# A change to a kernel

A Trainium2 kernel in raw Bass. Each change is traced through the code before it is run; then its result is given, and at the end why.

## The inputs

From the reference program:

~~~python
D_MODEL = 2048
BATCH = 1
SEQ = 256
DEPTH = 1
N_META = 16
BLOCK = 128
PAD = BLOCK - N_META
EPS = 1e-6
NEG = -1e30
FOX_HEADS = 8
FOX_HEAD_DIM = D_MODEL // 16
FOX_WIDTH = FOX_HEADS * FOX_HEAD_DIM
CONV_CH = D_MODEL // 2
CONV_K = 3
GLA_HEADS = 4
GLA_DK = D_MODEL // 16
GLA_DV = D_MODEL // 8
GLA_RANK = 16
GLA_TAU = 16.0
D_FF = D_MODEL * 11 // 4
MLP_CONV_K = 3
SPLIT_SIZES = (FOX_WIDTH, FOX_WIDTH, FOX_WIDTH, FOX_HEADS,
               CONV_CH, CONV_CH, CONV_CH,
               GLA_HEADS * GLA_DK, GLA_HEADS * GLA_DK, GLA_HEADS * GLA_DV, GLA_HEADS * GLA_DV, GLA_RANK,
               D_MODEL, D_MODEL, D_MODEL)
N_IN = sum(SPLIT_SIZES)
SPLIT_POINTS = tuple(sum(SPLIT_SIZES[:i + 1]) for i in range(len(SPLIT_SIZES) - 1))
FOX_F_START = 3 * FOX_WIDTH
kernel_name = 'hybrid_fox_shortconv_gla_block'
_drawn_inputs = setup_inputs
def setup_inputs(seed: int = 0) -> dict:
    key = jax.random.key(seed)
    ks = jax.random.split(key, 20)
    def nrm(k, shape, scale):
        return jax.random.normal(k, shape, jnp.float32) * scale
    w_in = nrm(ks[3], (DEPTH, D_MODEL, N_IN), D_MODEL ** -0.5)
    w_in = w_in.at[:, :, FOX_F_START:FOX_F_START + FOX_HEADS].multiply(0.1)
    return {
        'x': nrm(ks[0], (BATCH, SEQ, D_MODEL), 1.0),
        'meta_tokens': nrm(ks[1], (N_META, D_MODEL), 1.0),
        'norm1_g': 1.0 + nrm(ks[2], (DEPTH, D_MODEL), 0.1),
        'w_in': w_in,
        'fox_b_f': 3.0 + nrm(ks[4], (DEPTH, FOX_HEADS), 0.1),
        'gate_b': nrm(ks[5], (DEPTH, 3 * D_MODEL), 0.01),
        'conv_w': nrm(ks[6], (DEPTH, CONV_K, CONV_CH), CONV_K ** -0.5),
        'gla_w_g2': nrm(ks[7], (DEPTH, GLA_RANK, GLA_HEADS * GLA_DK), GLA_RANK ** -0.5),
        'gla_b_g': nrm(ks[8], (DEPTH, GLA_HEADS * GLA_DK), 0.1),
        'gla_norm_g': 1.0 + nrm(ks[9], (DEPTH, GLA_HEADS * GLA_DV), 0.1),
        'w_a_o': nrm(ks[10], (DEPTH, FOX_WIDTH, D_MODEL), FOX_WIDTH ** -0.5),
        'w_b_o': nrm(ks[11], (DEPTH, CONV_CH, D_MODEL), CONV_CH ** -0.5),
        'w_c_o': nrm(ks[12], (DEPTH, GLA_HEADS * GLA_DV, D_MODEL), (GLA_HEADS * GLA_DV) ** -0.5),
        'w_o': nrm(ks[13], (DEPTH, D_MODEL, D_MODEL), D_MODEL ** -0.5),
        'norm2_g': 1.0 + nrm(ks[14], (DEPTH, D_MODEL), 0.1),
        'w_up': nrm(ks[15], (DEPTH, D_MODEL, 2 * D_FF), D_MODEL ** -0.5),
        'mlp_conv_w': nrm(ks[16], (DEPTH, MLP_CONV_K, 2 * D_FF), MLP_CONV_K ** -0.5),
        'w_down': nrm(ks[17], (DEPTH, D_FF, D_MODEL), D_FF ** -0.5),
        'final_norm_g': 1.0 + nrm(ks[18], (D_MODEL,), 0.1),
    }
def setup_inputs(seed=0):
    import zlib
    import numpy as np
    out = dict(_drawn_inputs(seed))
    spreads = {}
    factors = {'fox_b_f': 50.656, 'gate_b': 24.155, 'gla_b_g': 4.522}
    for name, (base, spread) in spreads.items():
        noise = np.random.default_rng([zlib.crc32(name.encode()), seed]).standard_normal(out[name].shape)
        drawn = base * np.exp(spread * noise) if base else spread * noise
        out[name] = __import__('jax').numpy.asarray(drawn.astype(out[name].dtype))
    for name, factor in factors.items():
        out[name] = (out[name] * factor).astype(out[name].dtype)
    return out
~~~

## The kernel

This version passes the check below. Parts that the changes do not touch are left out, as marked.

~~~python
from contextlib import ExitStack
import concourse.bass as bass
from concourse import mybir
ALU = mybir.AluOpType
ACT = mybir.ActivationFunctionType
F32 = mybir.dt.float32
F32R = mybir.dt.float32r
AX_X = mybir.AxisListType.X
P = 128
EPS = 1e-6
NEG = -1e30
SLOTS = 4
# ... lines 13 to 17 left out
    def __init__(self, prev, trips, segments, double=()):
        self.trips, self.n = trips, sum(segments)
        self.parts = [2 if m in double else 1 for m in range(len(segments))]
        self.base = prev.base + prev.trips * prev.n if prev else SLOTS
# ... lines 22 to 40 left out
def hybrid_layer(nc, x, meta_tokens, norm1_g, w_in, fox_b_f, gate_b, conv_w, gla_w_g2, gla_b_g,
# ... lines 42 to 44 left out
    META = meta_tokens.shape[0]
    T = META + SEQ
    KT = D // P
    FH = fox_b_f.shape[1]
    CONV_K, CH = conv_w.shape[1:]
    FW = w_a_o.shape[1]
    RANK, GK = gla_w_g2.shape[1:]
    GH = GK // P
    GV = w_c_o.shape[1]
    DFF = w_down.shape[1]
    FT = DFF // P
    BKT = FW // P
    Q0 = META - (CONV_K - 1)
    NQ = T - Q0
    QM = META - Q0
# ... lines 60 to 82 left out
    BR = Phase(None, GH, [4] * 9, double=(3,))
# ... lines 84 to 92 left out
    NCV = CONV_K * CH // P
# ... lines 94 to 97 left out
    with ExitStack() as ctx:
        def sem(name):
            return ctx.enter_context(nc.semaphore(name))
        keep = ExitStack()
        def sb(name, shape, dt=F32, scope=None):
            return (scope or keep).enter_context(nc.sbuf_tensor(name, shape, dt))
        ps = ctx.enter_context(nc.psum_tensor("ps", [P, 8, 512], F32))
        AUX = [ps[:, 4 + b, :] for b in range(4)]
# ... lines 106 to 111 left out
        hT = sb("hT", [P, KT, T])
        par = sb("par", [P, 2 * KT + 3 * KT + 8 + GH])
        cvw = sb("cvw", [P, CONV_K, CH // P])
# ... lines 115 to 121 stand in the diff
        newt = sb("newt", [P, T])
        rinv = newt
        rstd = sb("rstd", [P, T])
# ... lines 125 to 129 left out
        bf = sb("bf", [FH, 1])
# ... lines 131 to 144 left out
        fmin = sb("fmin", [FH, T], F32, pro)
        flog = sb("flog", [FH, T], F32, pro)
# ... lines 147 to 152 left out
        br_out = ExitStack()
        bo_h = sb("bo_h", [P, 3, BKT, NQ], F32R, br_out)
        bo_l = sb("bo_l", [P, 3, BKT, NQ], F32R, br_out)
# ... lines 156 to 165 stand in the diff
        fv = sb("fv", [P, 2, T], F32, brt)
        fk = sb("fk", [P, 2, T], F32, brt)
# ... lines 168 to 174 stand in the diff
        psum_row = sb("psum_row", [P, 2, 3], F32, brt)
        pinv = sb("pinv", [P, 2, 3], F32, brt)
        gates = ExitStack()
# ... lines 178 to 184 stand in the diff
        kdtok0 = sb("kdtok0", [META, P], F32, brt)
        gvt = sb("gvt", [P, 2, DV], F32, brt)
        gvt0 = sb("gvt0", [META, DV], F32, brt)
        att = sb("att", [P, T], F32, brt)
        state = sb("state", [P, 2, DV], F32, brt)
        cc, ch = fv[:, :, 0:NC], fk[:, :, 0:NC]
# ... lines 191 to 195 left out
        ql = sb("ql", [P, LV, T], F32, early)
        kl = sb("kl", [P, LV, T], F32, early)
        lprod = kl[:].rearrange("p l t -> p (l t)")[:, 0:NA + NB]
# ... lines 199 to 206 stand in the diff
        brt.close()
        gtt = ExitStack()
        mix_h = sb("mix_h", [P, KT, NQ], F32R, gtt)
# ... lines 210 to 224 left out
        NG = D // DCOLS
# ... lines 226 to 243 left out
        const_set, mask_step = sem("const_set"), sem("mask_step")
# ... lines 245 to 252 left out
        z_ps, z_abs, z_min, z_exp, z_log, f_log = (sem(n) for n in ("z_ps", "z_abs", "z_min", "z_exp", "z_log", "f_log"))
        gate_ready = sem("gate_ready")
        b_ready = sem("b_ready")
        c_ready, ctok_ps, ctok_copied = sem("c_ready"), sem("ctok_ps"), sem("ctok_copied")
# ... lines 257 to 259 left out
        kd_ready, off_ready, tri_ready, qe_ready = sem("kd_ready"), sem("off_ready"), sem("tri_ready"), sem("qe_ready")
        kd_ps, kdtok_ready, gv_ps, gvt_ready = sem("kd_ps"), sem("kdtok_ready"), sem("gv_ps"), sem("gvt_ready")
        off_ps, tri_ps, st0_ps, st1_ps = sem("off_ps"), sem("tri_ps"), sem("st0_ps"), sem("st1_ps")
# ... lines 263 to 269 stand in the diff
        h2_hi, h2_lo, h2_squared, h2sq_sum = (sem(n) for n in ("h2_hi", "h2_lo", "h2_squared", "h2sq_sum"))
        r2_ps, r2_step, r2_inv, r2_root = sem("r2_ps"), sem("r2_step"), sem("r2_inv"), sem("r2_root")
        gate_conv, gate_silu, act_full, act_hi, act_lo = (sem(n) for n in ("gate_conv", "gate_silu", "act_full", "act_hi_ok", "act_lo_ok"))
# ... lines 273 to 294 left out
        def _(sp):
# ... lines 296 to 313 left out
            for i in range(BR.trips):
                for p_, col in enumerate((SC_C, SC_H, SC_B)):
                    branch_panels(i, p_, col)
                    if i + p_ == 0:
                        for at, src, rows in ((N2, norm2_g[0], KT),
                                              (GB, gate_b[0], 3 * KT), (GN, gla_norm_g[0], 8), (BG, gla_b_g[0], GH)):
                            sp.dma_start(prow[at:at + rows, 0, :], src.rearrange("(a b) -> a b", b=P)).then_inc(par_in, 16)
# ... lines 321 to 326 left out
                for q in range(4):
                    sp.wait_ge(lo_ready, BR.before(i, 12 + q))
# ... lines 329 to 348 left out
            for i in range(DN.trips):
                for q in range(DN.n):
# ... lines 351 to 357 left out
                    if i == 0 and q == SLOTS:
                        sp.wait_ge(set_free[1], DN_SET[1])
                        sp.dma_start(gf[:].rearrange("p g n -> p (g n)"), final_norm_g.partition_broadcast(P)).then_inc(gf_in, 16)
            for n, (g, b) in enumerate(((0, 0), (1, 0), (NG - 1, 0), (0, 1), (NG - 1, 1))):
# ... lines 362 to 365 left out
        def _(pool):
            nc.gpsimd.memset(ident[:], 0.0).then_inc(const_set, 1)
            pool.wait_ge(const_set, 1)
            nc.gpsimd.affine_select(out=ident[:], in_=ident[:], compare_op=ALU.not_equal, fill=1.0, base=0,
                                    pattern=[[-1, P]], channel_multiplier=1).then_inc(const_set, 1)
# ... lines 371 to 384 stand in the diff
                     (blocks(blockd[:, META:T], 2, SB), P // SB, SB, SB)]
            for level, at in ((32, 0), (16, NA), (8, NA + 2 * P)):
                right = blocks(lmask[:, at:at + 2 * P], 2, 2 * level)[:, :, :, level:]
# ... lines 388 to 390 left out
            for n, (view, count, step, keys) in enumerate(masks):
# ... lines 392 to 394 left out
                nc.gpsimd.affine_select(out=view, in_=view, compare_op=ALU.is_ge, fill=0.0, base=0,
                                        pattern=[[0, chunks_], [-step, count], [0, width]], channel_multiplier=1).then_inc(mask_step, 1)
                pool.wait_ge(mask_step, 3 * n + 2)
                nc.gpsimd.affine_select(out=view, in_=view, compare_op=ALU.is_ge, fill=0.0, base=keys - 1,
                                        pattern=[[0, chunks_], [step, count], [0, width]], channel_multiplier=-1).then_inc(mask_step, 1)
            pool.wait_ge(narrow_zero, 2)
            pool.wait_ge(landed[2], 16)
            nc.gpsimd.dma_start(nw[:, :, 0:FH], wi[:, FOX_F:FOX_F + FH].rearrange("(k p) n -> p k n", p=P)).then_inc(narrow_in, 16)
            nc.gpsimd.dma_start(nw[:, :, FH:FH + RANK],
                                wi[:, GLA_LR:GLA_LR + RANK].rearrange("(k p) n -> p k n", p=P)).then_inc(narrow_in, 16)
            for j in range(4):
                nc.gpsimd.dma_start(wg2[NWC * j + FH:NWC * j + FH + RANK, :], gla_w_g2[0]).then_inc(wg2_in, 16)
# ... lines 407 to 412 stand in the diff
                nc.gpsimd.tensor_tensor(ybuf[:, g], ybuf[:, g], gf[:, g].unsqueeze(1).broadcast_to([P, 2, DCOLS]),
                                        ALU.mult).then_inc(y_gained, 1)
        @block.scalar
        def _(act):
            def round_panel(ph, i, q):
# ... lines 418 to 420 left out
                nc.scalar.copy(hi[:, s, :], raw[:, s, :]).then_inc(hi_ready, 1)
# ... lines 422 to 424 left out
            act.wait_ge(const_set, 3)
            nc.scalar.activation(warm[:], ones[:, 0:1], ACT.Sqrt)
            act.wait_ge(g1_ps, 1)
            nc.scalar.copy(g1[:], ps[:, 2, 0:KT]).then_inc(g1_ok, 1)
# ... lines 429 to 452 left out
            def first_branch(q):
# ... lines 454 to 465 left out
                if q == 7:
                    act.wait_ge(small_in, 16)
                    act.wait_ge(z_min, 1)
# ... lines 469 to 473 left out
                    ins.then_inc(z_abs, 1)
                if q == 8:
                    act.wait_ge(f_abs, 1)
                    nc.scalar.activation(flog[:], flog[:], ACT.Exp, scale=-1.0)
                    act.wait_ge(z_abs, 1)
                    nc.scalar.activation(lall[:], lall[:], ACT.Exp, scale=-1.0).then_inc(z_exp, 1)
                if q == 9:
                    act.wait_ge(z_exp, 1)
                    nc.scalar.activation(flog[:], flog[:], ACT.Ln, bias=ones[0:FH, 0:1]).then_inc(f_log, 1)
                    nc.scalar.activation(lall[:], lall[:], ACT.Ln, bias=ones[:, 0:1]).then_inc(z_log, 1)
            def mixers(i, q):
# ... lines 485 to 501 left out
                if q == 8:
                    act.wait_ge(kd_ps, i + 1)
                    nc.scalar.copy(kdtok0[:], AUX[0][0:META, 0:P])
                    nc.scalar.copy(kdtok[:], AUX[0][:, P:2 * P]).then_inc(kdtok_ready, 1)
                if q == 11:
                    act.wait_ge(gv_ps, i + 1)
                    nc.scalar.copy(gvt[:].rearrange("p c v -> p (c v)"), AUX[2][:, 0:2 * DV])
                    nc.scalar.copy(gvt0[:], AUX[3][0:META, 0:DV]).then_inc(gvt_ready, 1)
                if q == 13:
                    act.wait_ge(st0_ps, i + 1)
                    nc.scalar.copy(state[:, 0, :], AUX[3][:, 0:DV]).then_inc(st0_ready, 1)
                if q == 15:
                    act.wait_ge(go_ps, i + 1)
                    nc.scalar.activation(osq[:], ps[:, 5:8:2, Q0:T], ACT.Square)
                    for e in range(2):
                        ins = nc.scalar.activation(on[:, e, :], AUX[1 + 2 * e][:, Q0:T], ACT.Copy,
                                                   scale=par[:, bass.ds(i * 2 + (GN + e), 1)])
                    ins.then_inc(go_copied, 1)
                if q == 17:
                    act.wait_ge(vt_ps, i + 1)
                    nc.scalar.copy(vtok[:].rearrange("p c h d -> p (c h d)"), AUX[2])
                    nc.scalar.copy(vtok0[:].rearrange("p h d -> p (h d)"), AUX[1][0:META, 0:2 * P]).then_inc(vtok_ready, 1)
# ... lines 524 to 533 stand in the diff
                    for rows, a, b, t in ((P, 0, T, 0), (P, T, T + META + P, 1), (QM, T + META + P, 432, 2)):
                        ins = nc.scalar.activation(sc[0:rows, h, a:b], sc[0:rows, h, a:b], ACT.Exp,
                                                   bias=nmax[0:rows, h, t:t + 1], accum_out=psum_row[0:rows, h, t:t + 1])
                    ins.then_inc(p_exp, 1)
# ... lines 538 to 555 stand in the diff
                    if i + q > 0:
                        round_panel(BR, i, q + LOOK)
                    if i == 0 and q < SCQ:
# ... lines 559 to 563 left out
                    if q == SCQ - 1:
                        act.wait_ge(ob_full, i + 1)
                        nc.scalar.copy(bo_h[:, 1, bass.ds(i * 2, 2), :], cy).then_inc(ob_hi, 1)
            def gate_trip(i, first):
                for q in range(GT.n):
# ... lines 569 to 580 left out
                    if q == GT.n - 1:
                        act.wait_ge(mix_full, i + 1)
                        nc.scalar.copy(mix_h[:, bass.ds(i * 2, 2), :], mixf[:]).then_inc(mix_hi, 1)
# ... lines 584 to 586 left out
            with act.Fori(0, WO.trips) as i:
                for q in range(WO.n):
                    round_panel(WO, i, q + LOOK)
                    if q % 4 == 3:
                        pair = q // 4
                        act.wait_ge(set_free[pair], i + (WO_SET[pair] + 1))
                        nc.scalar.activation(osqm[:], hT[:, bass.ds(i * 4 + 2 * pair, 2), Q0:T], ACT.Square).then_inc(h2_squared, 1)
# ... lines 594 to 598 left out
            def up_trip(i, first):
                for q in range(UP.n):
# ... lines 601 to 607 left out
                    if q == UP.n - 1:
                        act.wait_ge(act_full, i + 1)
                        nc.scalar.copy(act_h[:, bass.ds(i * 2, 2), :], yu[:]).then_inc(act_hi, 1)
# ... lines 611 to 656 left out
        def _(dve):
            chain = [0, 0, 0]
            def link(ins):
                chain[2] += 1
                ins.then_inc(vec, 1)
            def linked(i):
                dve.wait_ge(vec, i * chain[1] + (chain[0] + chain[2]))
# ... lines 664 to 672 left out
            def split_panel(ph, i, q):
                s = ph.slot(q)
                dve.wait_ge(hi_ready, ph.panel(i, q) + 1)
                nc.vector.tensor_tensor(lo[:, s, :], raw[:, s, :], hi[:, s, :].bitcast(F32),
                                        ALU.subtract).then_inc(lo_ready, 1)
            def pair_done(ph, i, q):
                dve.wait_ge(panel_used, ph.panel(i, q) + 1)
            def root_step(i, n):
                link(nc.vector.tensor_tensor(newt[:, 0:n], rstd[:, 0:n], rstd[:, 0:n], ALU.mult))
                linked(i)
                link(nc.vector.scalar_tensor_tensor(out=newt[:, 0:n], in0=newt[:, 0:n], scalar=-0.5, in1=var[:, 0:n],
                                                    op0=ALU.mult, op1=ALU.mult))
                linked(i)
                link(nc.vector.scalar_tensor_tensor(out=rstd[:, 0:n], in0=newt[:, 0:n], scalar=1.5, in1=rstd[:, 0:n],
                                                    op0=ALU.add, op1=ALU.mult))
                linked(i)
            def evacuate(dst, ph, i, q, st, n, a=0):
# ... lines 690 to 696 stand in the diff
            nc.vector.tensor_reduce(fsel[:], ident[:].rearrange("p (j r) -> p r j", r=NWC)[:, 0:FH, :], AX_X, ALU.add).then_inc(sel_ready, 1)
            nc.vector.tensor_reduce(msel[:], ident[:].rearrange("p (c m) -> p m c", m=META), AX_X, ALU.add).then_inc(sel_ready, 1)
            nc.vector.memset(sst[:], 1.0)
            nc.vector.memset(psum_row[:], 1.0)
            nc.vector.memset(gqk[:, 0, 0:Q0], 0.0)
            link(nc.vector.memset(every[:], 0.0))
            linked(0)
            link(nc.vector.memset(subs(every[:])[:, :, 0:1], 1.0))
# ... lines 705 to 722 left out
            def first_branch(q):
# ... lines 724 to 751 left out
                if q == 6:
# ... lines 753 to 759 left out
                    ins.then_inc(z_min, 1)
                if q == 10:
                    dve.wait_ge(z_min, 1)
                    dve.wait_ge(f_log, 1)
                    nc.vector.tensor_tensor_scan(crow[:], fmin[:], flog[:], 0.0, ALU.add, ALU.subtract).then_inc(c_ready, 1)
                    dve.wait_ge(z_log, 1)
                    for g in range(GH):
                        for a, b in ((0, META), (META, META + P), (META + P, T)):
                            ins = nc.vector.tensor_tensor_scan(ball[:, g, a:b], zall[:, g, a:b], lall[:, g, a:b], 0.0, ALU.add, ALU.subtract)
                        ins.then_inc(b_ready, 1)
                if q == SCQ - 1:
                    dve.wait_ge(mask_step, 21)
                    dve.wait_ge(c_ready, 1)
                    dve.wait_ge(b_ready, GH)
            def mixers(i, q):
# ... lines 775 to 791 stand in the diff
                                                      ALU.subtract)
                    if q == 2:
                        ins.then_inc(tri_sub, 1)
                if q == 3:
                    for n, level in enumerate(LEVELS):
                        a = 0 if level == META // 2 else META
                        own = bh[:, a:T].rearrange("p (i t) -> p i t", t=2 * level)
                        nc.vector.tensor_tensor(ql[:, n, a:T].rearrange("p (i t) -> p i t", t=2 * level), own,
                                                own[:, :, level - 1:level].broadcast_to([P, (T - a) // (2 * level), 2 * level]),
                                                ALU.subtract)
                    nc.vector.tensor_scalar(kd[:, 0:META], bh[:, 0:META], bh[:, META - 1:META], None, ALU.subtract)
                    nc.vector.tensor_scalar(kd[:, META:META + P], bh[:, META:META + P], bh[:, META + P - 1:META + P], None,
                                            ALU.subtract).then_inc(off_sub, 1)
                if q == 5:
# ... lines 806 to 820 left out
                    nc.vector.tensor_tensor(qe[:], gqk[:, 0, :], eb[:], ALU.mult).then_inc(qe_ready, 1)
# ... lines 822 to 847 left out
                if q == 13:
# ... lines 849 to 852 left out
                    nc.vector.tensor_tensor(att[:, META:T], att[:, META:T], lprod[:, 0:2 * P], ALU.add).then_inc(att_ready, 1)
                    dve.wait_ge(st0_ready, i + 1)
                    dve.wait_ge(st1_ps, i + 1)
                    nc.vector.scalar_tensor_tensor(out=state[:, 1, :], in0=state[:, 0, :], scalar=eb[:, META + P - 1:META + P],
                                                   in1=AUX[2][:, 0:DV], op0=ALU.mult, op1=ALU.add).then_inc(st1_ready, 1)
                if q == 16:
                    dve.wait_ge(go_copied, i + 1)
                    nc.vector.tensor_tensor(osq[:, 0, :], osq[:, 0, :], osq[:, 1, :], ALU.add).then_inc(gsq_sum, 1)
                if q == 18:
                    dve.wait_ge(gstat_ps, i + 1)
                    link(nc.vector.tensor_scalar(var[:, 0:NQ], AUX[0][:, 0:NQ], 1.0 / DV, EPS, ALU.mult, ALU.add))
                    linked(0)
                    nc.vector.reciprocal(rinv[:, 0:NQ], var[:, 0:NQ]).then_inc(gstat_inv, 1)
                if q == 20:
# ... lines 867 to 869 left out
                    link(nc.vector.tensor_tensor(on, on, rstd[:, 0:NQ].unsqueeze(1).broadcast_to([P, 2, NQ]), ALU.mult))
                if q in (21, 22):
# ... lines 872 to 888 stand in the diff
                    ins.then_inc(smax_ready, 1)
                if q == 24:
                    for h in range(2):
                        dve.wait_ge(p_exp, i * 2 + (h + 1))
                        link(nc.vector.reciprocal(pinv[:, h, :], psum_row[:, h, :]))
                        linked(0)
                        for rows, a, b, t in ((P, 0, T, 0), (P, T, T + META + P, 1), (QM, T + META + P, 432, 2)):
                            ins = nc.vector.tensor_scalar(sc[0:rows, h, a:b], sc[0:rows, h, a:b], pinv[0:rows, h, t:t + 1],
                                                          None, ALU.mult)
                        ins.then_inc(p_ready, 1)
# ... lines 899 to 912 left out
                if q == 30:
                    dve.wait_ge(oa_hi, i + 1)
                    nc.vector.tensor_tensor(bo_l[:, 0, bass.ds(i * 2, 2), :], ps[:, 5:8:2, Q0:T],
                                            bo_h[:, 0, bass.ds(i * 2, 2), :].bitcast(F32), ALU.subtract).then_inc(oa_lo, 1)
# ... lines 917 to 929 left out
            def conv_branch(i, q):
# ... lines 931 to 953 left out
                if q == SCQ - 1:
# ... lines 955 to 957 left out
                    nc.vector.tensor_tensor(bo_l[:, 1, bass.ds(i * 2, 2), :], cy,
                                            bo_h[:, 1, bass.ds(i * 2, 2), :].bitcast(F32), ALU.subtract).then_inc(bo_lo, 1)
# ... lines 960 to 972 left out
            def gate_trip(i, first):
                if not first:
                    trip(1)
                for q in range(GT.n):
# ... lines 977 to 995 left out
                    if q == 17:
# ... lines 997 to 999 left out
                        nc.vector.tensor_tensor(mixf[:], mixf[:], mixt[:], ALU.add).then_inc(mix_full, 1)
                        dve.wait_ge(mix_hi, i + 1)
                        nc.vector.tensor_tensor(mix_l[:, bass.ds(i * 2, 2), :], mixf[:],
                                                mix_h[:, bass.ds(i * 2, 2), :].bitcast(F32), ALU.subtract).then_inc(mix_lo, 1)
# ... lines 1004 to 1011 left out
            with dve.Fori(0, WO.trips) as i:
                for q in range(WO.n):
                    split_panel(WO, i, q + LOOK)
                    if q % 4 == 3:
                        pair = q // 4
                        at = bass.ds(i * 4 + 2 * pair, 2)
                        pair_done(WO, i, q)
                        nc.vector.tensor_tensor(hT[:, at, Q0:T], hT[:, at, Q0:T], pset(pair, NQ), ALU.add).then_inc(set_free[pair], 1)
                        dve.wait_ge(h2_squared, i * 2 + (pair + 1))
                        for n in range(2):
                            nc.vector.tensor_tensor(sqsum[:, 0:NQ], sqsum[:, 0:NQ], osqm[:, n, :], ALU.add).then_inc(h2sq_sum, 1)
# ... lines 1023 to 1030 left out
            def up_trip(i, first):
                trip(5)
                for q in range(UP.n):
                    split_panel(UP, i, q + LOOK)
                    if first and q == 1:
                        dve.wait_ge(r2_ps, 1)
                        nc.vector.tensor_scalar(var[:, 0:NQ], AUX[0][:, 0:NQ], 1.0 / D, EPS, ALU.mult, ALU.add).then_inc(r2_step, 1)
                        dve.wait_ge(r2_step, 1)
                        nc.vector.reciprocal(rinv[:, 0:NQ], var[:, 0:NQ]).then_inc(r2_inv, 1)
                    if first and q == 2:
# ... lines 1041 to 1046 left out
                        nc.vector.scalar_tensor_tensor(out=rstd[:, 0:NQ], in0=newt[:, 0:NQ], scalar=1.5, in1=rstd[:, 0:NQ],
                                                       op0=ALU.add, op1=ALU.mult).then_inc(r2_step, 1)
# ... lines 1049 to 1069 left out
                    if q == UP.n - 1:
# ... lines 1071 to 1073 left out
                        nc.vector.tensor_tensor(act_l[:, bass.ds(i * 2, 2), :], yu[:],
                                                act_h[:, bass.ds(i * 2, 2), :].bitcast(F32), ALU.subtract).then_inc(act_lo, 1)
# ... lines 1076 to 1079 left out
            def down_trip(i):
                for q in range(DN.n):
                    if not (i == DN.trips - 1 and q + LOOK >= DN.n):
                        split_panel(DN, i, q + LOOK)
                    if q % DQ == DQ - 1:
# ... lines 1085 to 1089 left out
                        for b in range(2):
                            nc.vector.tensor_tensor(ybuf[:, g, b, :], ybuf[:, g, b, :], ps[:, 2 * (g % 2) + b, :],
                                                    ALU.add).then_inc(set_free[g % 2], 1)
            for i in range(DN.trips):
                down_trip(i)
            def add_last(b):
                dve.wait_ge(last_ps, b + 1)
                part = ybuf[:, NG - 1, b, :]
                nc.vector.tensor_tensor(part, part, ps[:, 2 * ((NG - 1) % 2) + b, :], ALU.add).then_inc(last_sum, 1)
# ... lines 1099 to 1104 left out
            def refine_last(b):
# ... lines 1106 to 1111 left out
                nc.vector.scalar_tensor_tensor(out=tokst[:, 2, b:b + 1], in0=tokst[:, 3, b:b + 1], scalar=1.5,
                                               in1=tokst[:, 2, b:b + 1], op0=ALU.add, op1=ALU.mult).then_inc(fst_ready, 1)
# ... lines 1114 to 1139 left out
        def _(pe):
# ... lines 1141 to 1158 left out
            pe.wait_ge(const_set, 3)
# ... lines 1160 to 1175 left out
            nc.tensor.transpose(ps[:, 2, 0:KT], prow[0:KT, 4, :], ident[0:KT, 0:KT]).then_inc(g1_ps, 1)
# ... lines 1177 to 1186 left out
            def first_branch(q):
                if q == 4:
# ... lines 1189 to 1192 left out
                    for k in range(CONV_K):
                        at = NPAR + NCV + k * 2 * FT
# ... lines 1195 to 1215 left out
            def gla_state_parts(i, q):
                if q == 7:
                    pe.wait_ge(kd_ready, i + 1)
                    nc.tensor.transpose(AUX[0][0:META, 0:P], kd[:, 0:META], ident[:])
                    nc.tensor.transpose(AUX[0][:, P:2 * P], kd[:, META:META + P], ident[:]).then_inc(kd_ps, 1)
                if q == 8:
                    pe.wait_ge(off_ready, i + 1)
                    for n, bank, at, skip in ((1, 1, 0, 0), (0, 1, 2 * P, 64), (2, 2, 0, 0), (3, 2, 2 * P, 0)):
                        for c in range(2):
                            tok = META + c * P
                            w = P - skip
                            nc.tensor.matmul(AUX[bank][:, at + c * w:at + (c + 1) * w], kl[:, n, tok:tok + P],
                                             ql[:, n, tok + skip:tok + P], start=True, stop=True)
                    nc.tensor.matmul(AUX[1][:, 3 * P:NA], kl[:, LV - 1, 0:P], ql[:, LV - 1, 0:META], start=True,
# ... lines 1230 to 1235 stand in the diff
                            nc.tensor.transpose(AUX[2][:, c * DV + e * P:c * DV + (e + 1) * P],
                                                gv[:, e, META + c * P:META + (c + 1) * P], ident[:])
                        ins = nc.tensor.transpose(AUX[3][0:META, e * P:(e + 1) * P], gv[:, e, 0:META], ident[:])
# ... lines 1239 to 1249 left out
            def gla_output(i):
                pe.wait_ge(st1_ready, i + 1)
                pe.wait_ge(att_ready, i + 1)
                pe.wait_ge(qe_ready, i + 1)
# ... lines 1254 to 1259 left out
                        nc.tensor.matmul(o[:, tok], gvt[:, c, cols], att[:, tok], start=True, stop=False)
                        ins = nc.tensor.matmul(o[:, tok], state[:, c, cols], qe[:, tok], start=False, stop=True)
                ins.then_inc(go_ps, 1)
# ... lines 1263 to 1306 stand in the diff
                    gla_output(i)
                if q == 17:
                    pe.wait_ge(gsq_sum, i + 1)
                    nc.tensor.matmul(AUX[0][:, 0:NQ], ones[:], osq[:, 0, :], start=True, stop=True).then_inc(gstat_ps, 1)
                if q == 16:
                    pe.wait_ge(go_copied, i + 1)
                    pe.wait_ge(set_free[0], i * BR_PER[0] + (BR_SET[0] + 3))
                    for h in range(2):
                        for c in range(2):
                            nc.tensor.transpose(AUX[2][:, (2 * c + h) * P:(2 * c + h + 1) * P],
                                                fv[:, h, META + c * P:META + (c + 1) * P], ident[:])
                        ins = nc.tensor.transpose(AUX[1][0:META, h * P:(h + 1) * P], fv[:, h, 0:META], ident[:])
# ... lines 1319 to 1331 stand in the diff
                    pair = q // 4
                    st = (0, 1, 2, 0, 1, 0, 1, 0, 1)[pair]
# ... lines 1334 to 1340 left out
                    if i == 0 and q == 12:
                        pe.wait_ge(z_abs, 1)
                        pe.wait_ge(z_min, 1)
# ... lines 1344 to 1354 left out
            def gate_trip(i, first):
                for q in range(GT.n):
# ... lines 1357 to 1368 left out
                    if first and q == 12:
                        pe.wait_ge(oa_lo, BR.trips)
# ... lines 1371 to 1453 left out
~~~

## The check

Each version is built for the chip and then run in the instruction-level simulator with its race detector on. The run must end, and the outputs must be finite and agree with the reference within bounds. A version can fail by a data race, a semaphore race, a deadlock, NaN or inf, wrong values, a read of memory that it has not written, or a refusal by the build. The simulator fills memory that was never written with NaN and refuses most reads of bytes that still belong to an earlier tile.

## Change 1, to the kernel above

~~~diff
--- before.py
+++ after.py
@@ -115,7 +115,6 @@
         mcw = sb("mcw", [P, CONV_K, 2 * FT])
         N2, GB, GN, BG = KT, 2 * KT, 5 * KT, 5 * KT + 8
         NPAR = BG + GH
-        ones_r = sb("ones_r", [32 + FH, P], F32R)
         ident = sb("ident", [P, P])
         ones = sb("ones", [P, P])
         var = sb("var", [P, T])
@@ -156,10 +155,9 @@
         brt = ExitStack()
         ball = sb("ball", [P, GH, T], F32, brt)
         crow = sb("crow", [FH, T], F32, brt)
+        crow_dram = nc.dram_tensor("crow_dram", [FH, T], F32, kind="Internal").ap()
         ctok = sb("ctok", [P, 2, FH], F32, brt)
         ctok0 = sb("ctok0", [QM, FH], F32, brt)
-        causal = sb("causal", [P, P], F32, brt)
-        causal0 = sb("causal0", [QM, META], F32, brt)
         blockd = sb("blockd", [P, T], F32, brt)
         every = sb("every", [P, P + SB], F32, brt)
         lmask = sb("lmask", [P, NA + NB], F32, brt)
@@ -168,7 +166,7 @@
         fq = sb("fq", [P, 2, T], F32, brt)
         gqk = sb("gqk", [P, 2, T], F32, brt)
         gv = sb("gv", [P, 2, T], F32, brt)
-        cneg = sb("cneg", [FH, 2, T], F32, brt)
+        crep = sb("crep", [P, 2, T], F32, brt)
         vtok = sb("vtok", [P, 2, 2, P], F32, brt)
         vtok0 = sb("vtok0", [META, 2, P], F32, brt)
         nmax = sb("nmax", [P, 2, 3], F32, brt)
@@ -178,7 +176,7 @@
         bh = sb("bh", [P, T], F32, gates)
         eb = sb("eb", [P, T], F32, gates)
         gates.close()
-        cst = sb("cst", [32 + FH, 2, T], F32R, brt)
+        cmask = sb("cmask", [P, 2, 432], F32, brt)
         kd = sb("kd", [P, META + P], F32, brt)
         qe = sb("qe", [P, T], F32, brt)
         kdtok = sb("kdtok", [P, P], F32, brt)
@@ -199,8 +197,8 @@
         early.close()
         late = ExitStack()
         sc = sb("sc", [P, 2, 432], F32, late)
-        pt = sb("pt", [P, 384], F32, late)
-        pt0 = sb("pt0", [META, 2 * P + QM], F32, late)
+        pt = sb("pt", [P, 2, 384], F32, late)
+        pt0 = sb("pt0", [META, 2, NQ], F32, late)
         osq = sb("osq", [P, 2, NQ], F32, late)
         sil = osq
         late.close()
@@ -263,7 +261,7 @@
         st0_ready, st1_ready, att_ready, go_ps, go_copied = (sem(n) for n in ("st0_ready", "st1_ready", "att_ready", "go_ps", "go_copied"))
         gsq_sum = sem("gsq_sum")
         gstat_ps, gstat_inv, gstat_root = sem("gstat_ps"), sem("gstat_inv"), sem("gstat_root")
-        cneg_ready, vt_ps, vtok_ready, score_ps = sem("cneg_ready"), sem("vt_ps"), sem("vtok_ready"), sem("score_ps")
+        crow_out, crep_in, cmask_step, cmask_ready, vt_ps, vtok_ready, score_ps = sem("crow_out"), sem("crep_in"), sem("cmask_step"), sem("cmask_ready"), sem("vt_ps"), sem("vtok_ready"), sem("score_ps")
         smax_ready, p_exp, p_ready, pt_ps, pt_copied, pv_ps = (sem(n) for n in ("smax_ready", "p_exp", "p_ready", "pt_ps", "pt_copied", "pv_ps"))
         r_neg, r_exp, oc_full, oc_hi, oa_hi, oa_lo, ob_full, ob_hi, bo_lo = (sem(n) for n in ("r_neg", "r_exp", "oc_full", "oc_hi", "oa_hi", "oa_lo", "ob_full", "ob_hi", "bo_lo"))
         mix_full, mix_hi, mix_lo = sem("mix_full"), sem("mix_hi"), sem("mix_lo")
@@ -371,14 +369,8 @@
             nc.gpsimd.memset(ones[:], 1.0).then_inc(const_set, 1)
             nc.gpsimd.memset(nw[:], 0.0).then_inc(narrow_zero, 1)
             nc.gpsimd.memset(wg2[:], 0.0).then_inc(narrow_zero, 1)
-            nc.gpsimd.memset(causal[:], 0.0).then_inc(const_set, 1)
-            nc.gpsimd.memset(causal0[:], 0.0).then_inc(const_set, 1)
             nc.gpsimd.memset(lmask[:], 0.0).then_inc(const_set, 1)
-            pool.wait_ge(const_set, 6)
-            nc.gpsimd.affine_select(out=causal0[:], in_=causal0[:], compare_op=ALU.is_ge, fill=NEG, base=Q0,
-                                    pattern=[[-1, META]], channel_multiplier=1)
-            nc.gpsimd.affine_select(out=causal[:], in_=causal[:], compare_op=ALU.is_ge, fill=NEG, base=0,
-                                    pattern=[[-1, P]], channel_multiplier=1)
+            pool.wait_ge(const_set, 4)
             def blocks(row, c, width):
                 return row.rearrange("p (c i t) -> p c i t", c=c, t=width)
             masks = [(blocks(blockd[:, 0:META], 1, SB), META // SB, SB, SB),
@@ -407,6 +399,31 @@
             pool.wait_ge(narrow_in, 32)
             pool.wait_ge(g1_ok, 1)
             nc.gpsimd.tensor_tensor(nws[:], nw[:], g1[:].unsqueeze(2).broadcast_to([P, KT, NWC]), ALU.mult).then_inc(narrow_ok, 1)
+            pool.wait_ge(c_ready, 1)
+            nc.gpsimd.dma_start(crow_dram, crow[:]).then_inc(crow_out, 16)
+            pool.wait_ge(crow_out, 16)
+            pool.wait_ge(ctok_copied, 1)
+            for i in range(BR.trips):
+                if i > 0:
+                    pool.wait_ge(cmask_ready, i)
+                    pool.wait_ge(smax_ready, 2 * i)
+                for h in range(2):
+                    nc.gpsimd.dma_start(crep[:, h, :], crow_dram[2 * i + h].partition_broadcast(P)).then_inc(crep_in, 16)
+                pool.wait_ge(crep_in, 32 * (i + 1))
+                pool.wait_ge(st1_ready, i + 1)
+                parts = ((P, 0, T, ctok[:, 1, :]), (P, T, META + P, ctok[:, 0, :]), (QM, T + META + P, META, ctok0[:]))
+                for h in range(2):
+                    for rows, at, keys, own in parts:
+                        ins = nc.gpsimd.tensor_scalar(cmask[0:rows, h, at:at + keys], crep[0:rows, h, 0:keys], -1.0,
+                                                      own[0:rows, 2 * i + h:2 * i + h + 1], ALU.mult, ALU.add)
+                ins.then_inc(cmask_step, 1)
+                pool.wait_ge(cmask_step, i + 1)
+                for h in range(2):
+                    for rows, at, keys, base in ((P, META + P, P, 0), (P, T + META, P, 0), (QM, T + META + P, META, Q0)):
+                        part = cmask[0:rows, h, at:at + keys]
+                        ins = nc.gpsimd.affine_select(out=part, in_=part, compare_op=ALU.is_ge, fill=NEG, base=base,
+                                                      pattern=[[-1, keys]], channel_multiplier=1)
+                ins.then_inc(cmask_ready, 1)
             pool.wait_ge(gf_in, 16)
             for g in range(NG - 1):
                 pool.wait_ge(y_squared, 2 * g + 2)
@@ -524,10 +541,10 @@
                 if q == 19:
                     act.wait_ge(gstat_inv, i + 1)
                     nc.scalar.activation(rstd[:, 0:NQ], rinv[:, 0:NQ], ACT.Sqrt).then_inc(gstat_root, 1)
-                if q == 21:
-                    act.wait_ge(ctok_ps, i + 1)
-                    nc.scalar.copy(ctok[:].rearrange("p b h -> p (b h)"), AUX[2][:, 0:2 * FH])
-                    nc.scalar.copy(ctok0[:], AUX[2][0:QM, 2 * FH:3 * FH]).then_inc(ctok_copied, 1)
+                if i == 0 and q == 5:
+                    act.wait_ge(ctok_ps, 1)
+                    nc.scalar.copy(ctok[:].rearrange("p b h -> p (b h)"), AUX[3][:, 0:2 * FH])
+                    nc.scalar.copy(ctok0[:], AUX[3][0:QM, 2 * FH:3 * FH]).then_inc(ctok_copied, 1)
                 if q in (22, 23):
                     h = q - 22
                     act.wait_ge(smax_ready, i * 2 + (h + 1))
@@ -538,18 +555,17 @@
                 if q == 25:
                     act.wait_ge(r_neg, i + 1)
                     nc.scalar.activation(sil[:], sil[:], ACT.Exp).then_inc(r_exp, 1)
-                if q in (26, 28):
-                    h = (q - 26) // 2
-                    act.wait_ge(pt_ps, i * 2 + (h + 1))
-                    if h:
-                        act.wait_ge(pv_ps, i * 2 + 1)
-                    nc.scalar.copy(pt[:], AUX[0][:, 0:384])
-                    nc.scalar.copy(pt0[:], AUX[2][0:META, 0:2 * P + QM]).then_inc(pt_copied, 1)
                 if q == 27:
+                    act.wait_ge(pt_ps, i + 1)
+                    for h in range(2):
+                        nc.scalar.copy(pt[:, h, :], AUX[h][:, 0:384])
+                        ins = nc.scalar.copy(pt0[:, h, :], AUX[2 + h][0:META, 0:NQ])
+                    ins.then_inc(pt_copied, 1)
+                if q == 28:
                     act.wait_ge(oc_full, i + 1)
                     nc.scalar.copy(bo_h[:, 2, bass.ds(i * 2, 2), :], sil[:]).then_inc(oc_hi, 1)
                 if q == 30:
-                    act.wait_ge(pv_ps, i * 2 + 2)
+                    act.wait_ge(pv_ps, i + 1)
                     nc.scalar.copy(bo_h[:, 0, bass.ds(i * 2, 2), :], ps[:, 5:8:2, Q0:T]).then_inc(oa_hi, 1)
             for i in range(BR.trips):
                 for q in range(BR.n):
@@ -690,7 +706,6 @@
                 pair_done(ph, i, q)
                 r = rs1[:, a:a + n].unsqueeze(1).broadcast_to([P, 2, n])
                 nc.vector.tensor_tensor(dst, pset(st, n), r, ALU.mult).then_inc(set_free[st], 1)
-            nc.vector.memset(ones_r[:].bitcast(F32), 1.0)
             dve.sem_inc(lo_ready, SLOTS)
             trip(0)
             dve.wait_ge(const_set, 2)
@@ -775,17 +790,6 @@
                 bs, q16, k16 = subs(bh[:]), subs(gqk[:, 0, :]), subs(gqk[:, 1, :])
                 if q == 0:
                     dve.wait_ge(bh_ready, i + 1)
-                if q == 14:
-                    dve.wait_ge(st1_ready, i + 1)
-                    link(nc.vector.memset(cst[:].bitcast(F32), 0.0))
-                    for h in range(2):
-                        ins = nc.vector.tensor_scalar(cneg[:, h, :], crow[:], ident[0:FH, bass.ds(i * 2 + h, 1)], -1.0,
-                                                      ALU.mult, ALU.mult)
-                    link(ins)
-                    linked(0)
-                    link(nc.vector.tensor_copy(cst[0:FH], cneg[:]))
-                    linked(0)
-                    nc.vector.tensor_tensor(cst[32:32 + FH], cneg[:], cst[0:FH].bitcast(F32), ALU.subtract).then_inc(cneg_ready, 1)
                 if q < 3:
                     for r in ((0, 1), (2, 3, 4), (5, 6, 7))[q]:
                         ins = nc.vector.tensor_tensor(tri_r(r), bs[:, :, r:SB], bs[:, :, r:r + 1].broadcast_to([P, NSB, SB - r]),
@@ -872,17 +876,10 @@
                     h = q - 21
                     S = AUX[1 + 2 * h]
                     dve.wait_ge(score_ps, i * 2 + (h + 1))
-                    dve.wait_ge(ctok_copied, i + 1)
-                    c1, c2 = ctok[:, 0, bass.ds(i * 2 + h, 1)], ctok[:, 1, bass.ds(i * 2 + h, 1)]
-                    nc.vector.scalar_tensor_tensor(out=sc[:, h, META + P:T], in0=S[:, META + P:T], scalar=c2, in1=causal[:],
-                                                   op0=ALU.add, op1=ALU.add)
-                    nc.vector.tensor_scalar(sc[:, h, 0:META + P], S[:, 0:META + P], c2, None, ALU.add)
-                    nc.vector.scalar_tensor_tensor(out=sc[:, h, T + META:T + META + P], in0=S[:, T + META:T + META + P], scalar=c1,
-                                                   in1=causal[:], op0=ALU.add, op1=ALU.add)
-                    nc.vector.tensor_scalar(sc[:, h, T:T + META], S[:, T:T + META], c1, None, ALU.add)
-                    link(nc.vector.scalar_tensor_tensor(out=sc[0:QM, h, T + META + P:432], in0=S[0:QM, T + META + P:432],
-                                                        scalar=ctok0[:, bass.ds(i * 2 + h, 1)], in1=causal0[:],
-                                                        op0=ALU.add, op1=ALU.add))
+                    dve.wait_ge(cmask_ready, i + 1)
+                    nc.vector.tensor_tensor(sc[:, h, 0:T + META + P], S[:, 0:T + META + P], cmask[:, h, 0:T + META + P], ALU.add)
+                    link(nc.vector.tensor_tensor(sc[0:QM, h, T + META + P:432], S[0:QM, T + META + P:432],
+                                                 cmask[0:QM, h, T + META + P:432], ALU.add))
                     linked(0)
                     for rows, a, b, t in ((P, 0, T, 0), (P, T, T + META + P, 1), (QM, T + META + P, 432, 2)):
                         ins = nc.vector.tensor_reduce(nmax[0:rows, h, t:t + 1], sc[0:rows, h, a:b], AX_X, ALU.max, negate=True)
@@ -1230,6 +1227,7 @@
                                      stop=True).then_inc(off_ps, 1)
                 if q == 10:
                     pe.wait_ge(off_masked, i + 1)
+                    pe.wait_ge(ctok_copied, 1)
                     pe.wait_ge(set_free[1], i * BR_PER[1] + (BR_SET[1] + 2))
                     for e in range(2):
                         for c in range(2):
@@ -1263,44 +1261,38 @@
             def fox_scores(i):
                 pe.wait_ge(set_free[0], i * BR_PER[0] + (BR_SET[0] + 4))
                 pe.wait_ge(set_free[1], i * BR_PER[1] + (BR_SET[1] + 3))
-                pe.wait_ge(cneg_ready, i + 1)
                 pe.wait_ge(vtok_ready, i + 1)
                 for h in range(2):
                     S = AUX[1 + 2 * h]
-                    for at, q_at, keys in ((0, META + P, T), (T, META, META + P)):
-                        nc.tensor.matmul(S[:, at:at + keys], fq[:, h, q_at:q_at + P], fk[:, h, 0:keys], start=True, stop=False)
-                        nc.tensor.matmul(S[:, at:at + keys], ones_r[:], cst[:, h, 0:keys], start=False, stop=True)
-                    at = T + META + P
-                    nc.tensor.matmul(S[:, at:at + META], ones_r[:], cst[:, h, 0:META], start=True, stop=False)
-                    nc.tensor.matmul(S[:, at:at + META], fq[:, h, Q0:Q0 + P], fk[:, h, 0:META], start=False,
+                    nc.tensor.matmul(S[:, 0:T], fq[:, h, META + P:T], fk[:, h, 0:T], start=True, stop=True)
+                    nc.tensor.matmul(S[:, T:T + META + P], fq[:, h, META:META + P], fk[:, h, 0:META + P], start=True, stop=True)
+                    nc.tensor.matmul(S[0:QM, T + META + P:432], fq[:, h, Q0:META], fk[:, h, 0:META], start=True,
                                      stop=True).then_inc(score_ps, 1)
+            def fox_rows():
+                pe.wait_ge(c_ready, 1)
+                pe.wait_ge(z_abs, 1)
+                pe.wait_ge(z_min, 1)
                 for c in range(2):
-                    nc.tensor.transpose(AUX[2][:, c * FH:(c + 1) * FH], crow[:, META + c * P:META + (c + 1) * P],
-                                        ident[0:FH, 0:FH])
-                nc.tensor.transpose(AUX[2][0:QM, 2 * FH:3 * FH], crow[:, Q0:META], ident[0:FH, 0:FH]).then_inc(ctok_ps, 1)
-            def fox_transposes(i, h):
-                pe.wait_ge(p_ready, i * 2 + (h + 1))
-                if h == 0:
-                    pe.wait_ge(ctok_copied, i + 1)
-                else:
-                    pe.wait_ge(pt_copied, i * 2 + 1)
-                t1 = T
-                nc.tensor.transpose(AUX[0][:, 0:P], sc[:, h, META + P:T], ident[:])
-                nc.tensor.transpose(AUX[0][:, P:2 * P], sc[:, h, META:META + P], ident[:])
-                nc.tensor.transpose(AUX[0][:, 2 * P:3 * P], sc[:, h, t1 + META:t1 + META + P], ident[:])
-                nc.tensor.transpose(AUX[2][0:META, 0:P], sc[:, h, 0:META], ident[:])
-                nc.tensor.transpose(AUX[2][0:META, P:2 * P], sc[:, h, t1:t1 + META], ident[:])
-                nc.tensor.transpose(AUX[2][0:META, 2 * P:2 * P + QM], sc[0:QM, h, t1 + META + P:t1 + 2 * META + P],
-                                    ident[0:QM, 0:QM]).then_inc(pt_ps, 1)
-            def fox_output(i, h):
-                pe.wait_ge(pt_copied, i * 2 + (h + 1))
-                o = AUX[1 + 2 * h]
-                nc.tensor.matmul(o[:, META + P:T], vtok[:, 1, h, :], pt[:, 0:P], start=True, stop=False)
-                nc.tensor.matmul(o[:, META + P:T], vtok[:, 0, h, :], pt[:, P:2 * P], start=False, stop=False)
-                nc.tensor.matmul(o[:, META + P:T], vtok0[:, h, :], pt0[:, 0:P], start=False, stop=True)
-                nc.tensor.matmul(o[:, META:META + P], vtok[:, 0, h, :], pt[:, 2 * P:3 * P], start=True, stop=False)
-                nc.tensor.matmul(o[:, META:META + P], vtok0[:, h, :], pt0[:, P:2 * P], start=False, stop=True)
-                nc.tensor.matmul(o[:, Q0:META], vtok0[:, h, :], pt0[:, 2 * P:2 * P + QM], start=True, stop=True).then_inc(pv_ps, 1)
+                    nc.tensor.transpose(AUX[3][:, c * FH:(c + 1) * FH], crow[:, META + c * P:META + (c + 1) * P], ident[0:FH, 0:FH])
+                nc.tensor.transpose(AUX[3][0:QM, 2 * FH:3 * FH], crow[:, Q0:META], ident[0:FH, 0:FH]).then_inc(ctok_ps, 1)
+            def fox_transposes(i):
+                pe.wait_ge(p_ready, i * 2 + 2)
+                for h in range(2):
+                    for n, at in enumerate((T + META, META, META + P)):
+                        nc.tensor.transpose(AUX[h][:, n * P:(n + 1) * P], sc[:, h, at:at + P], ident[:])
+                for h in range(2):
+                    nc.tensor.transpose(AUX[2 + h][0:META, QM:QM + P], sc[:, h, T:T + META], ident[:])
+                    nc.tensor.transpose(AUX[2 + h][0:META, QM + P:NQ], sc[:, h, 0:META], ident[:])
+                    ins = nc.tensor.transpose(AUX[2 + h][0:META, 0:QM], sc[0:QM, h, T + META + P:432], ident[0:QM, 0:QM])
+                ins.then_inc(pt_ps, 1)
+            def fox_output(i):
+                pe.wait_ge(pt_copied, i + 1)
+                for h in range(2):
+                    o = AUX[1 + 2 * h]
+                    nc.tensor.matmul(o[:, Q0:T], vtok0[:, h, :], pt0[:, h, :], start=True, stop=False)
+                    nc.tensor.matmul(o[:, META:T], vtok[:, 0, h, :], pt[:, h, 0:2 * P], start=False, stop=False)
+                    ins = nc.tensor.matmul(o[:, META + P:T], vtok[:, 1, h, :], pt[:, h, 2 * P:3 * P], start=False, stop=True)
+                ins.then_inc(pv_ps, 1)
             def mixers(i, q):
                 gla_state_parts(i, q)
                 if q == 14:
@@ -1319,13 +1311,12 @@
                     ins.then_inc(vt_ps, 1)
                 if q == 20:
                     fox_scores(i)
-                if q == 25:
-                    fox_transposes(i, 0)
-                if q == 27:
-                    fox_transposes(i, 1)
-                    fox_output(i, 0)
+                if q == 26:
+                    fox_transposes(i)
                 if q == 29:
-                    fox_output(i, 1)
+                    fox_output(i)
+                if i == 0 and q == 4:
+                    fox_rows()
             window = [(C0, NC), (C0, NC), (Q0, NQ)] + [(0, T)] * 4 + [(Q0, NQ)] * 2
             for i in range(BR.trips):
                 for q in range(BR.n):
~~~

### Trace

1. Hunk list, no judgement.
- `ones_r`, `causal`, `causal0` and `cst` go. `crow_dram`, a DRAM tensor [8, 272], is added.
- `cneg` [8,2,272] becomes `crep` [128,2,272]. `cst` becomes `cmask` [128,2,432] behind `gates.close()`.
- `pt` and `pt0` gain a head axis, which shifts `osq`.
- `cneg_ready` goes. `crow_out`, `crep_in`, `cmask_step` and `cmask_ready` come in.
- Pool loses two memsets and two selects; `wait_ge(const_set, 6)` becomes 4. It gains the crow store and a four-trip mask loop.
- ScalarE copies `ctok` once, at q 5 from AUX[3]. It copies both heads' transposes at q 27, and `oc_hi` moves to q 28. `pv_ps` counts once per trip.
- VectorE drops the `cst` block; the scores take `cmask`.
- TensorE gets `fox_rows` at i 0, q 4, plain score matmuls, merged transposes at q 26 and merged output at q 29.

2. Constants: T=272, META=16, Q0=14, QM=2, NQ=258. `const_set` receives ident memset 1, select 2, ones memset 3, lmask memset 4, so `pool.wait_ge(const_set, 4)` is met. The other printed waits ask for 1, 2 or 3. Closed. The removed `ones_r` was read only by the removed score matmuls.

3. Space. `ones_r` frees 512 bytes, `causal` 512, `causal0` 64. `cst` held 2·272·4 = 2176 and `cmask` holds 3456, so +1280. `pt` goes from 1536 to 3072 and `pt0` from 1032 to 2064. `cneg` already reserved 2176 bytes on all 128 partitions. Growth is at most about 2.7 KiB; the total cannot be formed because allocations are left out.

4. Is the DRAM round trip ordered? VectorE's scan writes `crow` and raises `c_ready`; Pool waits for 1, stores, then `pool.wait_ge(crow_out, 16)` before any reload. The Trainium skill's DMA page says only the full increment means the data landed. In trip i two loads raise `crep_in` by 32, and the wait is `32 * (i + 1)`: 32, 64, 96, 128. Two DMAs share the semaphore, but the wait takes the sum of both, with none of the next trip in flight. Closed.

5. Can a reload overwrite `crep` or `cmask` too early? At i=1 Pool waits `cmask_ready` 1, raised by the last select of trip 0, behind the `cmask_step` wait on the tensor_scalars that read `crep`. It also waits `smax_ready` 2, raised after both heads' adds have read `cmask`. At i=3 the values are 3 and 6. VectorE waits `cmask_ready, i + 1` before reading. The loop closes without a cycle: trip i of Pool needs only trip i's `st1_ready` (q 13) and trip i-1's maxima.

6. Does `cmask` collide with `bh` and `eb`? Those two take 1088 + 1088 = 2176 bytes, which are freed, so `cmask` starts on `bh`, covers `eb`, and runs 1280 bytes further, ahead of `kd`. The last printed read of `eb` is the `state[:, 1, :]` op that itself raises `st1_ready`, and Pool waits for `st1_ready, i + 1` before its first tensor_scalar. The removed cst memset began behind the same increment. The writer of `bh` for the next trip is left out. VectorE waits for it through `bh_ready`, so it is another engine. If it is ScalarE, the `smax_ready` waits at q 22 and 23 put it after the mask's reads.

7. Pool's two passes over `cmask`: the skill's GPSIMD page warns that consecutive Pool instructions do not synchronise the cores. The `cmask_step` wait stands between them. Operands are SBUF fp32, the pointer scalar is [rows,1], and no PSUM is touched.

8. Mask values. Columns 0..271 use `ctok[:,1]`, 272..415 use `ctok[:,0]`, 416..431 use `ctok0` on 2 rows. `crep * -1 + own` gives c_query − c_key. The selects start at 144, 288 and 416 with bases 0, 0 and 14, and keep query ≥ key. These are exactly the parts where `causal` and `causal0` were added. Every column read later is written.

9. `fox_rows` writes AUX[3], bank 7. It waits `z_abs` and `z_min`, the waits the kernel already uses before its mixers, plus `c_ready`. ScalarE copies at q 5; TensorE waits `ctok_copied` at q 10 before the `gv` transposes write AUX[3]. In between, the printed q 7 and q 8 write AUX[0], AUX[1] and AUX[2] only. For i>0 nothing writes `ctok` again. Does ScalarE at q 5 block TensorE at q 4? Panels are rounded LOOK ahead, so TensorE has what it needs for q 4. No cycle is seen.

10. Scores. S[:,0:272], S[:,272:416] and S[0:2,416:432] share a bank, each a single start/stop matmul, so a later start clears only bits of finished groups. The lhsT `fq[:, h, 14:16]` gives 2 output rows, matching the reads on `0:QM`. VectorE adds one PSUM and one SBUF input, which is legal. Dropping the waits on `cneg_ready` and on the later `ctok_copied` leaves no reader uncovered.

11. Transposes. `p_ready` 2i+2 means VectorE is past reading S in banks 5 and 7, so AUX[0..3] may be rewritten. The earlier AUX[2] content was `vtok` data, copied before `vtok_ready`, which the scores waited for. AUX[0] held `gstat`, read by VectorE at q 18. `pt` columns: 0:128 from 288 (block 1, keys 0), 128:256 from 16 (block 2, keys 0), 256:384 from 144 (block 2, keys 1). `pt0`: 0:2 meta queries, 2:130 block 1, 130:258 block 2.

12. Output. First `o[:, 14:272]` gets `vtok0`·`pt0` with start; then `o[:,16:272]` adds `vtok[0]`·`pt[0:256]`; then `o[:,144:272]` adds `vtok[1]`·`pt[256:384]`. Each column receives the right key blocks. Columns 14..143 are in no matmul with stop=True; the skill's PSUM page says `last_mm` has no observable effect on hardware, so on the chip the values stand. AUX[1] and AUX[3] still held transposes, but `pt_copied, i + 1` rises on the last of ScalarE's four copies. One head's start cannot hurt the other: banks 5 and 7.

13. Reuse next trip. ScalarE waits `pv_ps, i + 1` at q 30 before trip i+1, covering `pt`, `pt0` and `vtok`. VectorE waits `oa_hi`, so `sc` and the early buffers aliased with the late ones are free. `osq` at its new offset is written at q 15 after `go_ps`, which follows `att_ready`, itself after the `lprod` read.

14. `oc_hi` at q 28: ScalarE reaches it after `pt_ps`, which needs VectorE's q 24 and TensorE's q 26. VectorE's wait for it is left out; no printed line of ScalarE's q 27 or 28 needs VectorE past that point except panel splits done LOOK ahead.

15. Weighing: no fault was found. The riskiest new access is Pool's write of `cmask` over `eb`, closed by `pool.wait_ge(st1_ready, i + 1)`. The remaining doubt is address shifts against scopes and waits on left-out lines, and the space total. The forecast is that the version passes.

Verdict before the run: it passes the check (chance of passing: 82 in 100).

### Result

The version passed the check. It also gave the right result on a Trainium2 chip.

## Why change 1 passed

A near version failed with a data race:

~~~text
RaceCondition: Single-core race (core 0)
READ(eb) without proper synchronization with prior op WRITE(cmask) which is Pool instruction #44, but this READ is only synchronized with Pool instructions through #39.
Prior Instruction I-953 :  PL TensorScalarPtr out=[dt.float32@cmask_set+272:[[864, 128], [1, 144]]] in=[dt.float32@crep_set:[[544, 128], [1, 144]], -1, dt.float32@ctok_set:[[16, 128], [1, 1]]] op0=AluOpType.mult reverse0=False op1=AluOpType.add reverse1=False apply_transpose=False is_tensor_scalar_addr=False is_scalar_tensor_tensor=False is_tensor_tensor_scan=False negate_second_output=False 
[cut]
~~~

From that version to this one:

~~~diff
--- before.py
+++ after.py
@@ -411,5 +411,5 @@
                     nc.gpsimd.dma_start(crep[:, h, :], crow_dram[2 * i + h].partition_broadcast(P)).then_inc(crep_in, 16)
                 pool.wait_ge(crep_in, 32 * (i + 1))
-                pool.wait_ge(qe_ready, i + 1)
+                pool.wait_ge(st1_ready, i + 1)
                 parts = ((P, 0, T, ctok[:, 1, :]), (P, T, META + P, ctok[:, 0, :]), (QM, T + META + P, META, ctok0[:]))
                 for h in range(2):
~~~

The version holds because Pool writes `cmask` only after the last printed read of `eb`. `bh` and `eb` leave the space when `gates.close()` runs, and `cmask` takes it. `bh` fills elements 0 to 271 and `eb` elements 272 to 543. The write in the message, `cmask_set+272` with `[1, 144]`, therefore covers `eb` columns 0 to 143.

VectorE's q 13 operation reads `scalar=eb[:, META + P - 1:META + P]`, which is column 143, and raises `st1_ready` itself. Pool's `pool.wait_ge(st1_ready, i + 1)` thus puts every write of `cmask` in trip i behind that read.

The near version waited on `qe_ready` instead. That rises on the VectorE operation that multiplies `eb` into `qe`, which stands before the `state` operation's read of column 143. The run reported a READ of `eb` not synchronized with a Pool write of `cmask`. The part of the message shown does not print the reader; it is likely this `state` operation. Swapping that one wait removed the race.

The rule comes from the code and the message: a tile that shares a freed tile's bytes may be written only once its writer is synchronized with the last reader, as here by waiting for the semaphore that this reader raises. For the next trip, Pool also waits `smax_ready` and `cmask_ready` before it rewrites `crep` and `cmask`.

The trace in hindsight. The forecast was right, and step 6 decided it: it named the `cmask` over `eb` overlap and the `st1_ready` wait, the very line on which the near version differs. Step 14's "no printed line of ScalarE's q 27 or 28 needs VectorE past that point" is unsupported: q 28 holds `act.wait_ge(oc_full, i + 1)`, and the line that raises `oc_full` is not printed. Step 6's "so it is another engine" does not follow either, since VectorE also waits on semaphores that it raises itself, such as `c_ready`. Step 6's writer of `bh`, step 9's panels rounded ahead and step 3's space total also rested on left-out lines. The pass settles those doubts about deadlock, space and left-out waits for this version.

To carry over. When a new tile takes the bytes of a closed scope and another engine writes it, list every read of the old tiles, and check that the writer's waits cover the last one, not only an earlier one.
